# A change to a kernel

A Trainium2 kernel in Tile for eight cores. Each change is traced through the code before it is run; then its result is given, and at the end why.

## The inputs

From the reference program:

~~~python
D_MODEL = 1024
BATCH = 1
SEQ = 1024
DEPTH = 1
CHUNK = 64
Q_BLOCK = 128
SB_HEADS = 8
SB_HEAD_DIM = 64
SB_WIDTH = SB_HEADS * SB_HEAD_DIM
DA_HEADS = 4
DA_HEAD_DIM = 64
DA_V_DIM = 2 * DA_HEAD_DIM
DA_QK_WIDTH = DA_HEADS * 2 * DA_HEAD_DIM
DA_V_WIDTH = DA_HEADS * DA_V_DIM
D_FF = 2816
N_SUB = 3
EPS = 1e-6
NEG = -1e30
IN_SIZES = (SB_WIDTH, SB_WIDTH, SB_WIDTH, DA_QK_WIDTH, DA_QK_WIDTH, DA_V_WIDTH, D_MODEL, D_MODEL)
IN_WIDTH = sum(IN_SIZES)
IN_SPLITS = tuple(int(v) for v in np.cumsum(IN_SIZES)[:-1])
kernel_name = "hybrid_stickbreak_diffattn_macaron_block"
_drawn_inputs = setup_float32
def setup_float32(seed: int = 0) -> dict:
    key = jax.random.key(0)
    ks = jax.random.split(key, 24)
    f32 = jnp.float32
    def dense(k, shape, fan_in):
        return jax.random.normal(k, shape, f32) * fan_in ** -0.5
    L, D, F = DEPTH, D_MODEL, D_FF
    return {
        "x": jax.random.normal(ks[0], (BATCH, SEQ, D), f32),
        "c": jax.random.normal(ks[1], (BATCH, D), f32),
        "w_ada": dense(ks[2], (L, D, N_SUB * 3 * D), D),
        "b_ada": 0.01 * jax.random.normal(ks[3], (L, N_SUB * 3 * D), f32),
        "norm_pre": 1.0 + 0.05 * jax.random.normal(ks[4], (L, N_SUB, D), f32),
        "norm_post": 1.0 + 0.05 * jax.random.normal(ks[5], (L, N_SUB, D), f32),
        "ffn1_w_gate": dense(ks[6], (L, D, F), D),
        "ffn1_w_up": dense(ks[7], (L, D, F), D),
        "ffn1_w_down": dense(ks[8], (L, F, D), F),
        "w_in": dense(ks[9], (L, D, IN_WIDTH), D),
        "da_lambda_q1": 0.1 * jax.random.normal(ks[10], (L, DA_HEAD_DIM), f32),
        "da_lambda_k1": 0.1 * jax.random.normal(ks[11], (L, DA_HEAD_DIM), f32),
        "da_lambda_q2": 0.1 * jax.random.normal(ks[12], (L, DA_HEAD_DIM), f32),
        "da_lambda_k2": 0.1 * jax.random.normal(ks[13], (L, DA_HEAD_DIM), f32),
        "da_subln": 1.0 + 0.05 * jax.random.normal(ks[14], (L, DA_V_DIM), f32),
        "w_branch_sb": dense(ks[15], (L, SB_WIDTH, D), SB_WIDTH),
        "w_branch_da": dense(ks[16], (L, DA_V_WIDTH, D), DA_V_WIDTH),
        "w_out": dense(ks[17], (L, D, D), D),
        "ffn2_w_gate": dense(ks[18], (L, D, F), D),
        "ffn2_w_up": dense(ks[19], (L, D, F), D),
        "ffn2_w_down": dense(ks[20], (L, F, D), F),
    }
def setup_float32(seed=0):
    import zlib
    import numpy as np
    out = dict(_drawn_inputs(seed))
    spreads = {}
    factors = {'b_ada': 3.752,
     'da_lambda_q1': 198.08,
     'da_subln': 3.326,
     'da_lambda_q2': 40.2,
     'da_lambda_k2': 8.0}
    for name, (base, spread) in spreads.items():
        noise = np.random.default_rng([zlib.crc32(name.encode()), seed]).standard_normal(out[name].shape)
        drawn = base * np.exp(spread * noise) if base else spread * noise
        out[name] = __import__('jax').numpy.asarray(drawn.astype(out[name].dtype))
    for name, factor in factors.items():
        out[name] = (out[name] * factor).astype(out[name].dtype)
    return out
def setup_inputs():
    return {k: jnp.asarray(v).astype(jnp.bfloat16) for k, v in setup_float32(0).items()}
~~~

## The kernel

This version passes the check below. Parts that the changes do not touch are left out, as marked.

~~~python
from contextlib import ExitStack
from concourse import mybir
import concourse.bass as bass
from concourse.masks import make_identity
bf = mybir.dt.bfloat16
f32 = mybir.dt.float32
i32 = mybir.dt.int32
A = mybir.AluOpType
AF = mybir.ActivationFunctionType
AX = mybir.AxisListType
EIGHT = ("core_a", "core_b", "hbm")
EPS = 1e-6
CH = [(0, 512), (512, 512)]
MT = [(0, 128), (128, 128), (256, 96)]
NC = 2
TL = [64, 64]
PARTS = [[(0, 64)], [(0, 32), (32, 32)]]
MM = 0.27
def input_shard_spec():
    return {
        "c": (None, EIGHT),
        "w_ada": (None, EIGHT, None),
        "ffn1_w_gate": (None, None, EIGHT),
        "ffn1_w_up": (None, None, EIGHT),
        "ffn1_w_down": (None, EIGHT, None),
        "ffn2_w_gate": (None, None, EIGHT),
        "ffn2_w_up": (None, None, EIGHT),
        "ffn2_w_down": (None, EIGHT, None),
    }
class Weaver:
    def __init__(self):
        self.now = 0.0
        self.tasks = []
        self.events = {}
    def spawn(self, prio, gen, at=0.0):
        self.tasks.append([at, prio, len(self.tasks), gen, None])
    def fire(self, name, delay=0.0):
        self.events[name] = self.now + delay
    def run(self):
        while self.tasks:
            for t in self.tasks:
                if t[4] is not None and t[4] in self.events:
                    t[0] = max(t[0], self.events[t[4]])
                    t[4] = None
            free = [t for t in self.tasks if t[4] is None]
            assert free, [t[4] for t in self.tasks]
            first = min(t[0] for t in free)
            self.now = max(self.now, first)
            t = min((t for t in free if t[0] <= self.now), key=lambda t: (t[1], t[2]))
            try:
                y = next(t[3])
            except StopIteration:
                self.tasks.remove(t)
                continue
            if isinstance(y, str):
                t[4] = y
            else:
                self.now += y[0]
                t[0] = self.now + y[1]
def kernel(tc, ins, outs):
    nc = tc.nc
    fin = [[nc.dram_tensor(f"fin{c}_{h}", [8 * tn, 1024], bf) for h, (_, tn) in enumerate(PARTS[c])] for c in range(NC)]
    wv_ = Weaver()
    fire = wv_.fire
    E = mybir.EngineType
    es = ExitStack()
    with es:
        es.enter_context(tc.manual_schedule(engines={E.PE, E.Activation, E.DVE, E.Pool, E.SP}))
        keep = es.enter_context(tc.sbuf_pool(name="keep", bufs=1))
        tmp = es.enter_context(tc.sbuf_pool(name="tmp", bufs=1))
        ps_mm = es.enter_context(tc.psum_pool(name="ps_mm", bufs=2))
        ps_sc = es.enter_context(tc.psum_pool(name="ps_sc", bufs=2))
        ps_ex = es.enter_context(tc.psum_pool(name="ps_ex", bufs=1))
        ps_sm = es.enter_context(tc.psum_pool(name="ps_sm", bufs=1))
        def sm_tile(shape, dt=f32):
            return ps_sm.tile(list(shape), dt, name="smt", tag="sm")
        def mm_tile(shape=(128, 512), dt=f32):
            return ps_mm.tile(list(shape), dt, name="mmt", tag="mm")
        def ex_tile(shape=(128, 512), dt=f32):
            return ps_ex.tile(list(shape), dt, name="ext", tag="ex")
        def sc_tile(shape=(128, 1024), dt=f32):
            return ps_sc.tile(list(shape), dt, name="sct", tag="sc")
        W = [keep.tile([128, 8, CH[c][1]], bf, name=f"W{c}") for c in range(NC)]
        Z = [keep.tile([128, 8, CH[c][1]], bf, name=f"Z{c}") for c in range(NC)]
        Y = [keep.tile([128, 8, 2 * TL[c]], bf, name=f"Y{c}") for c in range(NC)]
        YS = [keep.tile([128, 8, 2 * TL[c]], bf, name=f"YS{c}") for c in range(NC)]
        U1s = [keep.tile([128, 8, TL[c]], bf, name=f"U1s{c}") for c in range(NC)]
        U2s = [keep.tile([128, 8, TL[c]], bf, name=f"U2s{c}") for c in range(NC)]
        hT = [keep.tile([128, 8, TL[c]], f32, name=f"hT{c}") for c in range(NC)]
        md0s = keep.tile([128, 16], f32, name="md0s")
        md0 = keep.tile([128, 8, 16], f32, name="md0")
        md1s = keep.tile([128, 56], f32, name="md1s")
        md1 = keep.tile([128, 8, 56], f32, name="md1")
# ... lines 94 to 100 left out
        sems = list(cc.sems)
        def send(dst, src, **kw):
            s = sems.pop()
            inc = cc.remote_dma_broadcast_einops(dst, src, remote_sem=s, **kw)
            cc.wait_inc(s, inc, acquire=[dst])
        last = {}
        def mm(*a, **k):
            last["pe"] = nc.tensor.matmul(*a, **k)
            return last["pe"]
        def load(out, in_, gate=None):
            d = nc.sync.dma_start(out=out, in_=in_)
            if gate is not None:
                tc.add_manual_dep(
                    d.ins,
                    gate.ins.name,
                    mybir.DependencyInfo(mybir.DependencyClass.Sync, mybir.DependencyReason.DATA),
                    reason="bulk load behind the exchanges",
                )
        p1 = tc.sbuf_pool(name="p1", bufs=1)
        p1p = p1.__enter__()
        wada0 = p1p.tile([128, 2048], bf, name="wada0")
        wada1 = p1p.tile([128, 7168], bf, name="wada1")
        rows = p1p.tile([128, 128], bf, name="rows")
        half = keep.tile([128, 1], f32, name="half")
# ... lines 125 to 131 left out
        xt = [p1p.tile([128, 2, 1024], bf, name=f"xt{i}") for i in range(4)]
        xs = [xt[i // 2][:, i % 2, :] for i in range(8)]
        def load_x(i):
            load(xt[i][:], ins["x"][0, 256 * i : 256 * i + 256, :].rearrange("(a p) f -> p a f", p=128))
        load_x(0)
        load_x(1)
        def ffn_tiles(n):
            wg = keep.tile([128, 8, 352], bf, name=f"wg{n}", tag="wg")
            wu = keep.tile([128, 8, 352], bf, name=f"wu{n}", tag="wu")
            wd = keep.tile([128, 3, 1024], bf, name=f"wd{n}", tag="wd")
            return wg, wu, wd
        def load_ffn(n, w, i, gate=None):
            if i < 2:
                v = ins[f"ffn{n}_w_{'gate' if i == 0 else 'up'}"][0].rearrange("(k p) f -> p k f", p=128)
                load(w[i][:], v, gate)
            else:
                d = ins[f"ffn{n}_w_down"][0]
                load(w[2][:, 0:2, :], d[0:256, :].rearrange("(k p) f -> p k f", p=128), gate)
                load(w[2][0:96, 2, :], d[256:352, :], gate)
# ... lines 151 to 155 left out
        warm = keep.tile([128, 1], f32, name="warm")
        nc.scalar.activation(warm[:], half[:], AF.Tanh)
        ident = keep.tile([128, 128], bf, name="ident")
        make_identity(nc, ident[:])
        def rsqrt(out, x, n):
            t = tmp.tile([128, n], f32, name="rs_t", tag=f"rs_t{n}", bufs=2)
            nc.vector.tensor_scalar(out.bitcast(i32), x.bitcast(i32), -0.5, 1597463007.0, A.mult, A.add)
            for _ in range(2):
                nc.vector.tensor_tensor(t[:], out, out, A.mult)
                nc.vector.scalar_tensor_tensor(t[:], t[:], -0.5, x, A.mult, A.mult)
                nc.vector.scalar_tensor_tensor(out, t[:], 1.5, out, A.add, A.mult)
        prow = mm_tile((128, 128), bf)
        nc.tensor.transpose(prow[:], rows[:], ident[:])
        cols = keep.tile([128, 128], f32, name="cols")
        nc.vector.tensor_copy(cols[:], prow[:])
        cs = keep.tile([128, 1], f32, name="cs")
        csb = keep.tile([128, 1], bf, name="csb")
        nc.scalar.activation(cs[:], cols[:, 120:121], AF.Tanh, scale=0.5)
        nc.vector.scalar_tensor_tensor(cs[:], cs[:], 1.0, cols[:, 120:121], A.add, A.mult)
        nc.vector.tensor_scalar(csb[:], cs[:], 0.5, None, A.mult)
        pm = ex_tile((128, 16))
        for j in range(16):
# ... lines 178 to 184 left out
        def warm_pe(n):
            p = sm_tile((128, 512))
            for _ in range(n):
                nc.tensor.matmul(p[:], ident[:], wada0[:, 0:512], start=True, stop=True)
        xsq = [p1p.tile([128, 1024], bf, name=f"xsq{j}") for j in range(2)]
        rsx = []
        pt_turn = [0]
        def pt_tile():
            pt_turn[0] += 1
            if pt_turn[0] % 2:
                return mm_tile((128, 512), bf)
            return sc_tile((128, 512), bf)
        def x_squares(h):
            ms = keep.tile([128, 4], f32, name=f"ms{h}")
            rs = keep.tile([128, 4], f32, name=f"rs{h}")
            for i in range(4):
                x_ = xs[4 * h + i]
                if h or i % 2 == 0:
                    nc.scalar.activation(xsq[0][:], x_, AF.Square, scale=1.0 / 32, accum_out=ms[:, i : i + 1])
                else:
                    nc.vector.tensor_tensor_reduce(xsq[1][:], x_, x_, 1.0 / 1024, 0.0, A.mult, A.add, ms[:, i : i + 1])
            nc.vector.tensor_scalar(ms[:], ms[:], EPS, None, A.add)
            rsqrt(rs[:], ms[:], 4)
            for i in range(4):
                x_ = xs[4 * h + i]
                if h:
                    nc.gpsimd.tensor_scalar(x_, x_, rs[:, i : i + 1], None, A.mult)
                elif i == 2:
                    nc.scalar.activation(x_, x_, AF.Copy, scale=rs[:, i : i + 1])
                else:
                    nc.vector.tensor_scalar(x_, x_, rs[:, i : i + 1], None, A.mult)
        def x_transposes(h, fp):
            for f in (2 * fp, 2 * fp + 1):
                pt = pt_tile()
                for i in range(4):
                    nc.tensor.transpose(
                        pt[:, 128 * i : 128 * i + 128], xs[4 * h + i][:, 128 * f : 128 * f + 128], ident[:]
                    )
                if f % 2:
                    nc.scalar.activation(
                        W[h][:, f, :], pt[:], AF.Identity, scale=a0[:, f : f + 1], bias=s0[:, f : f + 1]
                    )
                else:
                    nc.vector.tensor_scalar(W[h][:, f, :], pt[:], a0[:, f : f + 1], s0[:, f : f + 1], A.mult, A.add)
        warm_pe(10)
        x_squares(0)
        red0 = keep.tile([128, 16], f32, name="red0")
        nc.vector.tensor_reduce(red0[:], md0[:].rearrange("p r v -> p v r"), AX.X, A.add)
        a0 = keep.tile([128, 8], f32, name="a0")
        s0 = keep.tile([128, 8], f32, name="s0")
        nc.vector.tensor_tensor(s0[:], red0[:, 0:8], cols[:, 0:8], A.add)
        nc.vector.tensor_tensor(a0[:], red0[:, 8:16], cols[:, 8:16], A.add)
        nc.vector.scalar_tensor_tensor(a0[:], a0[:], 1.0, cols[:, 72:80], A.add, A.mult)
        for fp in range(4):
            x_transposes(0, fp)
        onesD = keep.tile([128, 128], bf, name="onesD")
        onesV = keep.tile([128, 128], bf, name="onesV")
        negm = keep.tile([128, 128], bf, name="negm")
        tab = keep.tile([128, 8, 4], f32, name="tab")
        sel = keep.tile([128, 4], f32, name="sel")
        B = keep.tile([128, 1024], f32, name="B")
        lqk = keep.tile([128, 4, 64], bf, name="lqk")
        subln = keep.tile([128, 1], bf, name="subln")
        coef = keep.tile([128, 1], f32, name="coef")
        sub = keep.tile([128, 1], f32, name="sub")
        def prep1():
            x_squares(1)
            yield 0.0, 11.0
            for fp in range(4):
                x_transposes(1, fp)
                yield 0.6, 0.5
            fire("W1")
        xo = p1p.tile([128, 1024], bf, name="xo")
        wq = keep.tile([128, 8, 128], bf, name="wq")
        wk = keep.tile([128, 8, 128], bf, name="wk")
        wv = keep.tile([128, 8, 192], bf, name="wv")
        wga = keep.tile([128, 8, 1024], bf, name="wga", tag="wga")
        wgd = keep.tile([128, 8, 1024], bf, name="wgd")
        win = ins["w_in"][0].rearrange("(k p) n -> p k n", p=128)
        D = {}
        def loads():
            yield 0.0, 1.0
            for c in range(NC):
                load(
                    xo[c * TL[c] : (c + 1) * TL[c], :],
                    ins["x"][0, bass.ds(pid * TL[c] + CH[c][0], TL[c]), :],
                    last["pe"],
                )
            fire("xo", 4.0)
            for h in range(4):
                load(wada1[:, 1792 * h : 1792 * h + 1792], ins["w_ada"][0, :, 2048 + 1792 * h : 3840 + 1792 * h], last["pe"])
                yield 0.0, 1.6
            fire("wada1", 2.5)
            for dst, off in (
                (wk[:, :, 0:64], o64 + 512),
                (wk[:, :, 64:128], o64 + 2048),
                (wq[:, :, 0:64], o64),
                (wq[:, :, 64:128], o64 + 1536),
                (wv[:, :, 0:64], o64 + 1024),
            ):
                load(dst, win[:, :, bass.ds(off, 64)], last["pe"])
                yield 0.0, 1.8
            load(wv[:, :, 64:192], win[:, :, bass.ds(o128 + 2560, 128)], last["pe"])
            yield 0.0, 1.8
            for t, off in ((wga, 3072), (wgd, 4096)):
                for k in range(0, 8, 2):
                    load(t[:, k : k + 2, :], win[:, k : k + 2, off : off + 1024], last["pe"])
                    yield 0.0, 1.9
            yield "p2"
            for n, w in (("w_branch_sb", D["wsb"]), ("w_branch_da", D["wda"])):
                for k in range(0, 4, 2):
                    load(w[:, k : k + 2], ins[n][0].rearrange("(k p) f -> p k f", p=128)[:, k : k + 2], last["pe"])
                    yield 0.0, 1.9
            yield "ffn11"
            D["w2"] = ffn_tiles(2)
            for i in range(3):
                load_ffn(2, D["w2"], i, last["pe"])
                yield 0.0, 2.5
            fire("w2", 2.0)
            yield "gA1"
            D["wo"] = keep.tile([128, 8, 1024], bf, name="wo", tag="wga")
            for k in range(0, 8, 2):
                load(
                    D["wo"][:, k : k + 2],
                    ins["w_out"][0].rearrange("(k p) f -> p k f", p=128)[:, k : k + 2],
                    last["pe"],
                )
            fire("wo", 4.0)
        def consts():
            nc.vector.memset(onesD[:], 1.0 / 1024)
            nc.vector.memset(onesV[:], 1.0 / 128)
            for j, n in enumerate(("da_lambda_q1", "da_lambda_k1", "da_lambda_q2", "da_lambda_k2")):
                nc.gpsimd.dma_start(out=lqk[:, j, :], in_=ins[n][0:1, :].to_broadcast([128, 64]))
            nc.gpsimd.dma_start(out=subln[:], in_=ins["da_subln"][0].rearrange("(p o) -> p o", o=1))
            yield 0.0, 0.0
            nc.gpsimd.memset(negm[:], 0.0)
            nc.gpsimd.affine_select(
                out=negm[:], in_=negm[:], compare_op=A.is_gt, fill=-1e30, base=0, pattern=[[1, 128]], channel_multiplier=-1
            )
            for r in range(8):
                nc.gpsimd.memset(tab[:, r, 0:1], -8.0 * 2.0 ** (-2.0 * (r // 2 + 1)))
                nc.gpsimd.memset(tab[:, r, 1:2], float(r % 2))
                nc.gpsimd.memset(tab[:, r, 2:3], float(1 - r % 2))
            nc.gpsimd.memset(tab[:, :, 3:4], 0.0)
            nc.gpsimd.iota(B[:].bitcast(i32), pattern=[[1, 1024]], base=-896, channel_multiplier=-1)
            yield 0.0, 6.0
            vpid = nc.vector.partition_id()
            nc.vector.tensor_copy(sel[:], tab[:, bass.ds(vpid, 1), :].rearrange("p o f -> p (o f)"))
            nc.scalar.activation(B[:], B[:].bitcast(i32), AF.Abs)
            yield 0.0, 1.5
            nc.vector.tensor_scalar(B[:], B[:], sel[:, 0:1], None, A.mult)
            nc.vector.memset(B[0:64, 960:1024], -8e30)
            lt = keep.tile([128, 64], f32, name="lt")
            ls = keep.tile([128, 2], f32, name="ls")
            for j in range(2):
                nc.vector.tensor_tensor_reduce(
                    lt[:], lqk[:, 2 * j, :], lqk[:, 2 * j + 1, :], 1.0, 0.0, A.mult, A.add, ls[:, j : j + 1]
                )
            yield 0.0, 1.0
            le = keep.tile([128, 2], f32, name="le")
            nc.scalar.activation(le[:], ls[:], AF.Exp)
            lam = keep.tile([128, 1], f32, name="lam")
            nc.vector.tensor_tensor(lam[:], le[:, 0:1], le[:, 1:2], A.subtract)
            nc.vector.tensor_scalar(lam[:], lam[:], 0.2, sel[:, 1:2], A.add, A.mult)
            nc.vector.tensor_tensor(coef[:], sel[:, 2:3], lam[:], A.subtract)
            nc.vector.tensor_scalar(sub[:], subln[:], 0.8, None, A.mult)
            fire("consts", 0.5)
        def own():
            yield "xo"
            px = ex_tile((128, 8, 128), bf)
            for f in range(8):
                nc.tensor.transpose(px[:, f, :], xo[:, 128 * f : 128 * f + 128], ident[:])
            for c in range(NC):
                nc.vector.tensor_copy(hT[c][:], px[:, :, c * TL[c] : (c + 1) * TL[c]])
            yield 0.7, 0.0
        G, av, sv = [], [a0], [s0[:]]
        def modul():
            yield "xo"
            yield "wada1"
            pm1 = ex_tile((128, 56))
            for j in range(56):
                mm(pm1[:, j : j + 1], wada1[:, 128 * j : 128 * j + 128], csb[:], start=True, stop=True)
            nc.vector.tensor_copy(md1s[:], pm1[:])
            send(md1[:], md1s[:], repeat="R p v -> S p R v")
            yield 3.0, 4.0
            mdb = keep.tile([128, 56], f32, name="mdb")
            nc.vector.tensor_reduce(mdb[:], md1[:].rearrange("p r v -> p v r"), AX.X, A.add)
            nc.vector.tensor_tensor(mdb[:], mdb[:], cols[:, 16:72], A.add)
            def vec(v):
                return mdb[:, 8 * (v - 2) : 8 * (v - 2) + 8]
            for i in range(3):
                g = keep.tile([128, 8], f32, name=f"G{i}")
                nc.vector.scalar_tensor_tensor(
                    g[:], vec(3 * i + 2), 0.5, cols[:, 96 + 8 * i : 104 + 8 * i], A.mult, A.mult
                )
                G.append(g)
            for i in (1, 2):
                a = keep.tile([128, 8], f32, name=f"a{i}")
                nc.vector.scalar_tensor_tensor(
                    a[:], vec(3 * i + 1), 1.0, cols[:, 72 + 8 * i : 80 + 8 * i], A.add, A.mult
                )
                av.append(a)
                sv.append(vec(3 * i))
            fire("mod", 2.0)
        def swap():
            yield "W1"
            yield "mod"
            p1.__exit__(None, None, None)
            p2 = es.enter_context(tc.sbuf_pool(name="p2", bufs=1, reuse_waits="tile"))
            D["p2"] = p2
            D["wsb"] = p2.tile([128, 4, 1024], bf, name="wsb")
            D["wda"] = p2.tile([128, 4, 1024], bf, name="wda")
            D["QT"] = p2.tile([128, 1024], bf, name="QT")
            D["KT"] = p2.tile([128, 1024], bf, name="KT")
            D["V"] = p2.tile([128, 8, 256], bf, name="V")
            fire("p2")
        def bc8(v, n):
            return v.rearrange("p (f o) -> p f o", o=1).to_broadcast([128, 8, n])
        def bct(v, n, m=8):
            return v.rearrange("p (o t) -> p o t", o=1).to_broadcast([128, m, n])
        def ffn(n, c, rhs, need, parts, dst):
            for e in need:
                yield e
            wg, wu, wd = w1 if n == 1 else D["w2"]
            T = CH[c][1]
            hs = []
            for m0, m in MT:
                pg = mm_tile()
                for k in range(8):
                    mm(pg[0:m, 0:T], wg[:, k, m0 : m0 + m], rhs(k), start=k == 0, stop=k == 7)
                th = tmp.tile([128, T], f32, name="th", bufs=2)
                nc.scalar.activation(th[0:m], pg[0:m, 0:T], AF.Tanh, scale=0.5)
                nc.vector.scalar_tensor_tensor(th[0:m], th[0:m], 1.0, pg[0:m, 0:T], A.add, A.mult)
                yield 8 * MM, 0.0
                pu = mm_tile()
                for k in range(8):
                    mm(pu[0:m, 0:T], wu[:, k, m0 : m0 + m], rhs(k), start=k == 0, stop=k == 7)
                hh = tmp.tile([128, T], bf, name="hh", bufs=3)
                nc.vector.scalar_tensor_tensor(hh[0:m], th[0:m], 0.5, pu[0:m, 0:T], A.mult, A.mult)
                hs.append(hh)
                yield 8 * MM, 0.0
            tn = parts[0][1]
            nb = 512 // (8 * tn)
            S = keep.tile([128, len(parts), 8, 8, tn], bf, name="S", tag="S")
            for h, (lo, _) in enumerate(parts):
                for f0 in range(0, 8, nb):
                    odd = (f0 // nb) % 2
                    pd = (mm_tile if odd else sc_tile)((128, nb, 8, tn))
                    for b in range(nb):
                        f = f0 + b
                        for k, (m0, m) in enumerate(MT):
                            mm(
                                pd[:, b],
                                wd[0:m, k, 128 * f : 128 * f + 128],
                                hs[k][0:m].rearrange("p (s t) -> p s t", s=8)[:, :, lo : lo + tn],
                                start=k == 0,
                                stop=k == 2,
                            )
                    o = S[:, h, :, f0 : f0 + nb, :]
                    src = pd[:].rearrange("p b s t -> p s b t")
                    if odd:
                        nc.scalar.copy(o, src)
                    else:
                        nc.vector.tensor_copy(o, src)
                    yield 3 * MM, 0.0
                d = dst[:] if len(parts) == 1 else dst[:, :, 8 * lo : 8 * lo + 8 * tn]
                send(d, S[:, h].rearrange("p s f t -> p s (f t)"), rearrange="R p S n -> S p R n")
                fire(f"F{n}{c}{h}", 0.6 + 0.06 * tn + 0.8)
            fire(f"ffn{n}{c}")
        def psum_sum(R, n):
            p = ex_tile()
            for r in range(8):
                mm(p[:, 0:n], ident[:], R[:, r], start=r == 0, stop=r == 7)
            return p
        def meansq_mm(sq, tl):
            pss = ex_tile((128, tl))
            for f in range(8):
                mm(pss[:], onesD[:], sq[:, f, :], start=f == 0, stop=f == 7)
            ms = tmp.tile([128, tl], f32, name="msq", tag=f"msq{tl}", bufs=2)
            nc.vector.tensor_scalar(ms[:], pss[:], EPS, None, A.add)
            rs = tmp.tile([128, tl], f32, name="rsq", tag=f"rsq{tl}", bufs=2)
            rsqrt(rs[:], ms[:], tl)
            return rs
        def square(src, scale, tl):
            sq = tmp.tile([128, 8, tl], bf, name="sq", tag="sq", bufs=3)
            nc.scalar.activation(sq[:].rearrange("p f t -> p (f t)"), src, AF.Square, scale=scale)
            return sq
        def post(p, i, h, scale, tl, out, cost):
            n = 8 * tl
            yg = tmp.tile([128, 8, tl], f32, name="yg", tag="yg", bufs=2)
            sq = square(p[:, 0:n], scale, tl)
            nc.vector.tensor_tensor(
                yg[:], p[:, 0:n].rearrange("p (f t) -> p f t", f=8), bc8(G[i][:], tl), A.mult
            )
            yield cost, 1.0
            rs = meansq_mm(sq, tl)
            nc.vector.tensor_tensor(yg[:], yg[:], bct(rs[:], tl), A.mult)
            nc.vector.tensor_tensor(out, h, yg[:], A.add)
        def pre(i, c, dst):
            tl = TL[c]
            sq = square(hT[c][:].rearrange("p f t -> p (f t)"), 1.0, tl)
            ua = tmp.tile([128, 8, tl], f32, name="ua", tag="ua", bufs=2)
            nc.gpsimd.tensor_tensor(ua[:], hT[c][:], bc8(av[i][:], tl), A.mult)
            yield 0.4, 4.8
            rs = meansq_mm(sq, tl)
            nc.vector.tensor_tensor(ua[:], ua[:], bct(rs[:], tl), A.mult)
            nc.vector.tensor_tensor(dst[:], ua[:], bc8(sv[i], tl), A.add)
            yield 0.4, 0.0
        def rhs0(c):
            return lambda k: W[c][:, k, :]
        def rhsg(t, c):
            v = t[:].rearrange("p r (f t) -> p r f t", f=8)
            return lambda k: v[:, :, k, :]
        def exchange1(c):
            yield f"F1{c}0"
            yield "mod"
            p = psum_sum(Z[c], 8 * TL[c])
            yield from post(p, 0, hT[c][:], 1.0, TL[c], hT[c][:], 8 * MM)
            yield from pre(1, c, U1s[c])
            send(W[c][:], U1s[c][:].rearrange("p f t -> p (f t)"), repeat="R p n -> S p R n")
            fire(f"U1s{c}", 3.5)
            fire(f"U1{c}", 3.5 + 3.6)
        TG = [[keep.tile([128, 8 * TL[c]], f32, name=f"tg{c}{b}") for b in range(2)] for c in range(NC)]
        def gates(c):
            yield f"U1s{c}"
            for br, w in enumerate((wga, wgd)):
                pg = mm_tile()
                tl = TL[c]
                for f in range(8):
                    for k in range(8):
                        mm(
                            pg[:, f * tl : (f + 1) * tl],
                            w[:, k, 128 * f : 128 * f + 128],
                            U1s[c][:, k, :],
                            start=k == 0,
                            stop=k == 7,
                        )
                nc.scalar.activation(TG[c][br][:], pg[:, 0 : 8 * tl], AF.Tanh, scale=0.5)
                if br == 0:
                    fire(f"gA{c}", 0.0)
                yield 2.4, 0.0
            fire(f"g{c}")
        def attention(c):
            t0, T = CH[c]
            nr = 128 // TL[c]
            nq = T // 128
            yield f"U1{c}"
            yield "p2"
            yield "consts"
# ... lines 534 to 538 left out
            def u_copy(i):
                uc = p2.tile([128, 8, nr, TL[c]], bf, name="uc", tag="row", bufs=4)
                nc.vector.tensor_copy(uc[:], Wv[:, :, nr * i : nr * i + nr, :])
                return uc
            ucs = [u_copy(0)]
            for w, dst, eng in ((wk, KT, 0), (wq, QT, 1)):
# ... lines 545 to 547 left out
                if eng:
                    nc.scalar.copy(dst[:, t0 : t0 + T], p[:, 0:T])
                else:
                    nc.vector.tensor_copy(dst[:, t0 : t0 + T], p[:, 0:T])
                yield 8 * MM, 0.0
            def v_proj(i):
                uc = ucs.pop()
                if i + 1 < nq:
                    ucs.append(u_copy(i + 1))
                p = mm_tile((128, 192))
                for k in range(8):
                    mm(p[:], uc[:, k].rearrange("p r t -> p (r t)"), wv[:, k, :], start=k == 0, stop=k == 7)
                kt = t0 // 128 + i
                nc.vector.tensor_scalar(V[:, kt, 0:64], p[:, 0:64], sel[:, 2:3], None, A.mult)
                nc.vector.tensor_scalar(V[:, kt, 64:128], p[:, 0:64], sel[:, 1:2], None, A.mult)
                nc.scalar.copy(V[:, kt, 128:256], p[:, 64:192])
            def scores(i):
                qt = t0 // 128 + i
                N = 128 * (qt + 1)
                qs = slice(128 * qt, 128 * qt + 128)
                pz = sc_tile()
                for n0 in range(0, N, 512):
                    n1 = min(N, n0 + 512)
                    end = n1 == N
                    mm(pz[:, n0:n1], QT[0:64, qs], KT[0:64, n0:n1], start=True, stop=not end, skip_group_check=True)
                    if end:
                        mm(pz[:, N - 128 : N], negm[:], ident[:], start=False, stop=True, skip_group_check=True)
                t = p2.tile([128, 1025], f32, name="t", bufs=2)
# ... lines 576 to 581 left out
                mx = tmp.tile([128, 1], f32, name="mx", bufs=3)
# ... lines 583 to 586 left out
                pe = p2.tile([128, 1024], bf, name="pe", tag="row", bufs=4)
                sm = tmp.tile([128, 1], f32, name="sm", bufs=3)
# ... lines 589 to 592 left out
                w = p2.tile([128, 1024], bf, name="w", tag="row", bufs=4)
# ... lines 594 to 597 left out
            def turn(i, src, a):
                nb = t0 // 128 + i + 1
                ptp = mm_tile((128, 8, 128), bf)
                for b in range(nb):
                    nc.tensor.transpose(ptp[:, b, :], src[:, 128 * b : 128 * b + 128], ident[:])
                wT = p2.tile([128, 8, 128], bf, name=f"wT{a}", bufs=1)
                nc.scalar.copy(wT[:, 0:nb, :], ptp[:, 0:nb, :])
                return wT
            def values(i, wTs):
                nb = t0 // 128 + i + 1
                po = sm_tile((128, 2, nr, TL[c]))
                for a, wT in wTs:
                    for b in range(nb):
                        mm(po[:, a], V[:, b, 128 * a : 128 * a + 128], wT[:, b, :], start=b == 0, stop=b == nb - 1)
                nc.vector.tensor_copy(
                    YS[c][:, nr * i : nr * i + nr, :].rearrange("p s (a t) -> p s a t", a=2),
                    po[:].rearrange("p a s t -> p s a t"),
                )
            def size(i):
                return (t0 // 128 + i + 1) / 8.0
# ... lines 618 to 640 left out
        def mix(c):
# ... lines 642 to 647 left out
            ya = tmp.tile([128, 4, tl], bf, name="ya")
            yd = tmp.tile([128, 4, tl], f32, name="yd")
            nc.vector.tensor_tensor(yd[:], Yv[:, :, 0, tl:], Yv[:, :, 1, tl:], A.add)
            sq = tmp.tile([128, 4, tl], bf, name="sqd")
# ... lines 652 to 656 left out
            ms = tmp.tile([128, 4 * tl], f32, name="msd")
            nc.vector.tensor_scalar(ms[:], pss[:, 0 : 4 * tl], EPS, None, A.add)
            rs = tmp.tile([128, 4 * tl], f32, name="rsd")
            rsqrt(rs[:], ms[:], 4 * tl)
            ydn = tmp.tile([128, 4, tl], bf, name="ydn")
            nc.vector.scalar_tensor_tensor(
                ydn[:], yd[:], sub[:], rs[:].rearrange("p (a t) -> p a t", a=4), A.mult, A.mult
            )
            yield f"g{c}"
            mg = tmp.tile([128, n], f32, name="mg")
            mgb = tmp.tile([128, 8, tl], bf, name="mgb")
            for br, (w, y) in enumerate(((D["wsb"], ya), (D["wda"], ydn))):
# ... lines 669 to 678 left out
                        )
                if br == 0:
                    nc.vector.scalar_tensor_tensor(mg[:], tg[:], 1.0, pb[:, 0:n], A.add, A.mult)
                    yield 1.2, 1.0
                else:
                    nc.vector.scalar_tensor_tensor(tg[:], tg[:], 1.0, pb[:, 0:n], A.add, A.mult)
                    nc.vector.tensor_tensor(mgb[:].rearrange("p f t -> p (f t)"), mg[:], tg[:], A.add)
                    yield 1.2, 1.5
            yield "wo"
            pz = ex_tile()
            for f in range(8):
                for k in range(8):
                    mm(
                        pz[:, f * tl : (f + 1) * tl],
                        D["wo"][:, k, 128 * f : 128 * f + 128],
                        mgb[:, k, :],
                        start=k == 0,
                        stop=k == 7,
                    )
            fire(f"mix{c}")
            yield from post(pz, 1, hT[c][:], 0.5, tl, hT[c][:], 2.4)
            yield from pre(2, c, U2s[c])
            send(Z[c][:], U2s[c][:].rearrange("p f t -> p (f t)"), repeat="R p n -> S p R n")
            fire(f"U2{c}", 3.5 + 3.6)
        def final(c, h):
            lo, tn = PARTS[c][h]
            n = 8 * tn
            yield f"F2{c}{h}"
            src = W[c][:] if len(PARTS[c]) == 1 else W[c][:, :, 8 * lo : 8 * lo + n]
            p = psum_sum(src, n)
            hb = tmp.tile([128, 8, tn], bf, name="hb", tag="hb")
            yield from post(p, 2, hT[c][:, :, lo : lo + tn], 1.0, tn, hb[:], 8 * MM * tn / 64)
            yield 0.4, 4.0
            pt = ex_tile((tn, 1024), bf)
            for f in range(8):
                nc.tensor.transpose(pt[:, 128 * f : 128 * f + 128], hb[:, f, :], ident[:])
            FS = tmp.tile([tn, 1024], bf, name="FS", tag="FS")
            nc.vector.tensor_copy(FS[:], pt[:])
            send(fin[c][h][:, :], FS[:], repeat="R t f -> S (R t) f")
            t0, T = CH[c]
            o = outs[0][0, t0 : t0 + T, :].rearrange("(r t) f -> r t f", r=8)[:, lo : lo + tn, :]
            nc.sync.dma_start(out=o, in_=fin[c][h][:, :].rearrange("(r t) f -> r t f", r=8))
            yield 0.6, 0.0
        sp = wv_.spawn
        sp(0, loads())
        sp(1, prep1(), 4.0)
        sp(2, consts(), 1.0)
        sp(2, own())
        sp(1, modul())
        sp(0, swap())
        sp(5, ffn(1, 0, rhs0(0), [], PARTS[0], Z[0]))
        sp(5, ffn(1, 1, rhs0(1), ["W1", "ffn10"], PARTS[0], Z[1]))
        for c in range(NC):
            sp(1, exchange1(c))
            sp(3, gates(c))
            sp(2, attention(c))
            sp(2, mix(c))
        sp(6, ffn(2, 0, rhsg(Z[0], 0), ["ffn11", "w2", "U20"], PARTS[0], W[0]))
        sp(6, ffn(2, 1, rhsg(Z[1], 1), ["ffn20", "w2", "U21"], PARTS[1], W[1]))
        for c in range(NC):
            for h in range(len(PARTS[c])):
                sp(1, final(c, h))
        wv_.run()
~~~

## The check

Each version is built for the chip and then run in the instruction-level simulator with its race detector on. The run must end, and the outputs must be finite and agree with the reference within bounds. A version can fail by a data race, a semaphore race, a deadlock, NaN or inf, wrong values, a read of memory that it has not written, or a refusal by the build. The simulator fills memory that was never written with NaN and refuses most reads of bytes that still belong to an earlier tile. Tile gives a tile its slot at its first write; tiles of one tag take their slots in the order in which the code first writes them, while other ready work may be reordered; a deadlock over slots is found when the kernel is built.

## Change 1, to the kernel above

~~~diff
--- before.py
+++ after.py
@@ -10,11 +10,12 @@
 AX = mybir.AxisListType
 EIGHT = ("core_a", "core_b", "hbm")
 EPS = 1e-6
-CH = [(0, 512), (512, 512)]
+CH = [(0, 512), (512, 256), (768, 256)]
 MT = [(0, 128), (128, 128), (256, 96)]
-NC = 2
-TL = [64, 64]
-PARTS = [[(0, 64)], [(0, 32), (32, 32)]]
+NC = len(CH)
+TL = [t // 8 for _, t in CH]
+TO = [t // 8 for t, _ in CH]
+PARTS = [[(0, t)] for t in TL]
 MM = 0.27
 def input_shard_spec():
     return {
@@ -158,7 +159,7 @@
         ident = keep.tile([128, 128], bf, name="ident")
         make_identity(nc, ident[:])
         def rsqrt(out, x, n):
-            t = tmp.tile([128, n], f32, name="rs_t", tag=f"rs_t{n}", bufs=2)
+            t = tmp.tile([128, n], f32, name="rs_t", tag="rs_s" if n <= 64 else "rs_l", bufs=2 if n <= 64 else 1)
             nc.vector.tensor_scalar(out.bitcast(i32), x.bitcast(i32), -0.5, 1597463007.0, A.mult, A.add)
             for _ in range(2):
                 nc.vector.tensor_tensor(t[:], out, out, A.mult)
@@ -195,39 +196,42 @@
                 return mm_tile((128, 512), bf)
             return sc_tile((128, 512), bf)
         def x_squares(h):
+            tiles = [CH[h][0] // 128 + i for i in range(CH[h][1] // 128)]
             ms = keep.tile([128, 4], f32, name=f"ms{h}")
             rs = keep.tile([128, 4], f32, name=f"rs{h}")
-            for i in range(4):
-                x_ = xs[4 * h + i]
+            n = len(tiles)
+            for i in range(n):
+                x_ = xs[tiles[i]]
                 if h or i % 2 == 0:
                     nc.scalar.activation(xsq[0][:], x_, AF.Square, scale=1.0 / 32, accum_out=ms[:, i : i + 1])
                 else:
                     nc.vector.tensor_tensor_reduce(xsq[1][:], x_, x_, 1.0 / 1024, 0.0, A.mult, A.add, ms[:, i : i + 1])
-            nc.vector.tensor_scalar(ms[:], ms[:], EPS, None, A.add)
-            rsqrt(rs[:], ms[:], 4)
-            for i in range(4):
-                x_ = xs[4 * h + i]
-                if h:
-                    nc.gpsimd.tensor_scalar(x_, x_, rs[:, i : i + 1], None, A.mult)
-                elif i == 2:
+            if h:
+                yield 0.0, 2.5
+            nc.vector.tensor_scalar(ms[:, 0:n], ms[:, 0:n], EPS, None, A.add)
+            rsqrt(rs[:, 0:n], ms[:, 0:n], n)
+            for i in range(n):
+                x_ = xs[tiles[i]]
+                if i == 2:
                     nc.scalar.activation(x_, x_, AF.Copy, scale=rs[:, i : i + 1])
                 else:
                     nc.vector.tensor_scalar(x_, x_, rs[:, i : i + 1], None, A.mult)
-        def x_transposes(h, fp):
-            for f in (2 * fp, 2 * fp + 1):
-                pt = pt_tile()
-                for i in range(4):
-                    nc.tensor.transpose(
-                        pt[:, 128 * i : 128 * i + 128], xs[4 * h + i][:, 128 * f : 128 * f + 128], ident[:]
-                    )
-                if f % 2:
-                    nc.scalar.activation(
-                        W[h][:, f, :], pt[:], AF.Identity, scale=a0[:, f : f + 1], bias=s0[:, f : f + 1]
-                    )
-                else:
-                    nc.vector.tensor_scalar(W[h][:, f, :], pt[:], a0[:, f : f + 1], s0[:, f : f + 1], A.mult, A.add)
+        def x_transposes(h, f):
+            t0, T = CH[h]
+            pt = pt_tile()
+            for i in range(T // 128):
+                nc.tensor.transpose(
+                    pt[:, 128 * i : 128 * i + 128], xs[t0 // 128 + i][:, 128 * f : 128 * f + 128], ident[:]
+                )
+            if f % 2:
+                nc.scalar.activation(
+                    W[h][:, f, :], pt[:, 0:T], AF.Identity, scale=a0[:, f : f + 1], bias=s0[:, f : f + 1]
+                )
+            else:
+                nc.vector.tensor_scalar(W[h][:, f, :], pt[:, 0:T], a0[:, f : f + 1], s0[:, f : f + 1], A.mult, A.add)
         warm_pe(10)
-        x_squares(0)
+        for _ in x_squares(0):
+            pass
         red0 = keep.tile([128, 16], f32, name="red0")
         nc.vector.tensor_reduce(red0[:], md0[:].rearrange("p r v -> p v r"), AX.X, A.add)
         a0 = keep.tile([128, 8], f32, name="a0")
@@ -235,8 +239,8 @@
         nc.vector.tensor_tensor(s0[:], red0[:, 0:8], cols[:, 0:8], A.add)
         nc.vector.tensor_tensor(a0[:], red0[:, 8:16], cols[:, 8:16], A.add)
         nc.vector.scalar_tensor_tensor(a0[:], a0[:], 1.0, cols[:, 72:80], A.add, A.mult)
-        for fp in range(4):
-            x_transposes(0, fp)
+        for f in range(8):
+            x_transposes(0, f)
         onesD = keep.tile([128, 128], bf, name="onesD")
         onesV = keep.tile([128, 128], bf, name="onesV")
         negm = keep.tile([128, 128], bf, name="negm")
@@ -247,13 +251,15 @@
         subln = keep.tile([128, 1], bf, name="subln")
         coef = keep.tile([128, 1], f32, name="coef")
         sub = keep.tile([128, 1], f32, name="sub")
-        def prep1():
-            x_squares(1)
-            yield 0.0, 11.0
-            for fp in range(4):
-                x_transposes(1, fp)
-                yield 0.6, 0.5
-            fire("W1")
+        def prep():
+            for c in range(1, NC):
+                yield from x_squares(c)
+                yield 0.0, 2.5
+                for f in range(8):
+                    x_transposes(c, f)
+                    if f % 2:
+                        yield 0.3, 1.2
+                fire(f"W{c}")
         xo = p1p.tile([128, 1024], bf, name="xo")
         wq = keep.tile([128, 8, 128], bf, name="wq")
         wk = keep.tile([128, 8, 128], bf, name="wk")
@@ -266,7 +272,7 @@
             yield 0.0, 1.0
             for c in range(NC):
                 load(
-                    xo[c * TL[c] : (c + 1) * TL[c], :],
+                    xo[TO[c] : TO[c] + TL[c], :],
                     ins["x"][0, bass.ds(pid * TL[c] + CH[c][0], TL[c]), :],
                     last["pe"],
                 )
@@ -295,7 +301,7 @@
                 for k in range(0, 4, 2):
                     load(w[:, k : k + 2], ins[n][0].rearrange("(k p) f -> p k f", p=128)[:, k : k + 2], last["pe"])
                     yield 0.0, 1.9
-            yield "ffn11"
+            yield f"ffn1{NC - 1}"
             D["w2"] = ffn_tiles(2)
             for i in range(3):
                 load_ffn(2, D["w2"], i, last["pe"])
@@ -355,7 +361,7 @@
             for f in range(8):
                 nc.tensor.transpose(px[:, f, :], xo[:, 128 * f : 128 * f + 128], ident[:])
             for c in range(NC):
-                nc.vector.tensor_copy(hT[c][:], px[:, :, c * TL[c] : (c + 1) * TL[c]])
+                nc.vector.tensor_copy(hT[c][:], px[:, :, TO[c] : TO[c] + TL[c]])
             yield 0.7, 0.0
         G, av, sv = [], [a0], [s0[:]]
         def modul():
@@ -387,7 +393,7 @@
                 sv.append(vec(3 * i))
             fire("mod", 2.0)
         def swap():
-            yield "W1"
+            yield f"W{NC - 1}"
             yield "mod"
             p1.__exit__(None, None, None)
             p2 = es.enter_context(tc.sbuf_pool(name="p2", bufs=1, reuse_waits="tile"))
@@ -402,27 +408,33 @@
             return v.rearrange("p (f o) -> p f o", o=1).to_broadcast([128, 8, n])
         def bct(v, n, m=8):
             return v.rearrange("p (o t) -> p o t", o=1).to_broadcast([128, m, n])
-        def ffn(n, c, rhs, need, parts, dst):
+        def ffn(n, c, rhs, need, dst):
             for e in need:
                 yield e
             wg, wu, wd = w1 if n == 1 else D["w2"]
             T = CH[c][1]
+            parts = PARTS[c] if n == 2 else [(0, TL[c])]
+            cost = T / 512 * MM
             hs = []
             for m0, m in MT:
                 pg = mm_tile()
                 for k in range(8):
                     mm(pg[0:m, 0:T], wg[:, k, m0 : m0 + m], rhs(k), start=k == 0, stop=k == 7)
+                    if k == 3 and T > 256:
+                        yield 4 * cost, 0.0
                 th = tmp.tile([128, T], f32, name="th", bufs=2)
                 nc.scalar.activation(th[0:m], pg[0:m, 0:T], AF.Tanh, scale=0.5)
                 nc.vector.scalar_tensor_tensor(th[0:m], th[0:m], 1.0, pg[0:m, 0:T], A.add, A.mult)
-                yield 8 * MM, 0.0
+                yield (4 if T > 256 else 8) * cost, 0.0
                 pu = mm_tile()
                 for k in range(8):
                     mm(pu[0:m, 0:T], wu[:, k, m0 : m0 + m], rhs(k), start=k == 0, stop=k == 7)
+                    if k == 3 and T > 256:
+                        yield 4 * cost, 0.0
                 hh = tmp.tile([128, T], bf, name="hh", bufs=3)
                 nc.vector.scalar_tensor_tensor(hh[0:m], th[0:m], 0.5, pu[0:m, 0:T], A.mult, A.mult)
                 hs.append(hh)
-                yield 8 * MM, 0.0
+                yield (4 if T > 256 else 8) * cost, 0.0
             tn = parts[0][1]
             nb = 512 // (8 * tn)
             S = keep.tile([128, len(parts), 8, 8, tn], bf, name="S", tag="S")
@@ -446,7 +458,7 @@
                         nc.scalar.copy(o, src)
                     else:
                         nc.vector.tensor_copy(o, src)
-                    yield 3 * MM, 0.0
+                    yield 3 * MM * nb * tn / 64, 0.0
                 d = dst[:] if len(parts) == 1 else dst[:, :, 8 * lo : 8 * lo + 8 * tn]
                 send(d, S[:, h].rearrange("p s f t -> p s (f t)"), rearrange="R p S n -> S p R n")
                 fire(f"F{n}{c}{h}", 0.6 + 0.06 * tn + 0.8)
@@ -460,9 +472,9 @@
             pss = ex_tile((128, tl))
             for f in range(8):
                 mm(pss[:], onesD[:], sq[:, f, :], start=f == 0, stop=f == 7)
-            ms = tmp.tile([128, tl], f32, name="msq", tag=f"msq{tl}", bufs=2)
+            ms = tmp.tile([128, tl], f32, name="msq", tag="msq", bufs=2)
             nc.vector.tensor_scalar(ms[:], pss[:], EPS, None, A.add)
-            rs = tmp.tile([128, tl], f32, name="rsq", tag=f"rsq{tl}", bufs=2)
+            rs = tmp.tile([128, tl], f32, name="rsq", tag="rsq", bufs=2)
             rsqrt(rs[:], ms[:], tl)
             return rs
         def square(src, scale, tl):
@@ -499,11 +511,11 @@
             yield f"F1{c}0"
             yield "mod"
             p = psum_sum(Z[c], 8 * TL[c])
-            yield from post(p, 0, hT[c][:], 1.0, TL[c], hT[c][:], 8 * MM)
+            yield from post(p, 0, hT[c][:], 1.0, TL[c], hT[c][:], 8 * MM * TL[c] / 64)
             yield from pre(1, c, U1s[c])
             send(W[c][:], U1s[c][:].rearrange("p f t -> p (f t)"), repeat="R p n -> S p R n")
-            fire(f"U1s{c}", 3.5)
-            fire(f"U1{c}", 3.5 + 3.6)
+            fire(f"U1s{c}", 2.5)
+            fire(f"U1{c}", 3.5 + 0.7 + 2.9 * TL[c] / 64)
         TG = [[keep.tile([128, 8 * TL[c]], f32, name=f"tg{c}{b}") for b in range(2)] for c in range(NC)]
         def gates(c):
             yield f"U1s{c}"
@@ -522,7 +534,7 @@
                 nc.scalar.activation(TG[c][br][:], pg[:, 0 : 8 * tl], AF.Tanh, scale=0.5)
                 if br == 0:
                     fire(f"gA{c}", 0.0)
-                yield 2.4, 0.0
+                yield 2.4 * tl / 64, 0.0
             fire(f"g{c}")
         def attention(c):
             t0, T = CH[c]
@@ -549,7 +561,7 @@
                     nc.scalar.copy(dst[:, t0 : t0 + T], p[:, 0:T])
                 else:
                     nc.vector.tensor_copy(dst[:, t0 : t0 + T], p[:, 0:T])
-                yield 8 * MM, 0.0
+                yield 8 * MM * T / 512, 0.0
             def v_proj(i):
                 uc = ucs.pop()
                 if i + 1 < nq:
@@ -679,11 +691,11 @@
                         )
                 if br == 0:
                     nc.vector.scalar_tensor_tensor(mg[:], tg[:], 1.0, pb[:, 0:n], A.add, A.mult)
-                    yield 1.2, 1.0
+                    yield 1.2 * tl / 64, 1.0
                 else:
                     nc.vector.scalar_tensor_tensor(tg[:], tg[:], 1.0, pb[:, 0:n], A.add, A.mult)
                     nc.vector.tensor_tensor(mgb[:].rearrange("p f t -> p (f t)"), mg[:], tg[:], A.add)
-                    yield 1.2, 1.5
+                    yield 1.2 * tl / 64, 1.5
             yield "wo"
             pz = ex_tile()
             for f in range(8):
@@ -696,10 +708,10 @@
                         stop=k == 7,
                     )
             fire(f"mix{c}")
-            yield from post(pz, 1, hT[c][:], 0.5, tl, hT[c][:], 2.4)
+            yield from post(pz, 1, hT[c][:], 0.5, tl, hT[c][:], 2.4 * tl / 64)
             yield from pre(2, c, U2s[c])
             send(Z[c][:], U2s[c][:].rearrange("p f t -> p (f t)"), repeat="R p n -> S p R n")
-            fire(f"U2{c}", 3.5 + 3.6)
+            fire(f"U2{c}", 3.5 + 0.7 + 2.9 * TL[c] / 64)
         def final(c, h):
             lo, tn = PARTS[c][h]
             n = 8 * tn
@@ -721,21 +733,22 @@
             yield 0.6, 0.0
         sp = wv_.spawn
         sp(0, loads())
-        sp(1, prep1(), 4.0)
+        sp(1, prep(), 4.0)
         sp(2, consts(), 1.0)
         sp(2, own())
         sp(1, modul())
         sp(0, swap())
-        sp(5, ffn(1, 0, rhs0(0), [], PARTS[0], Z[0]))
-        sp(5, ffn(1, 1, rhs0(1), ["W1", "ffn10"], PARTS[0], Z[1]))
+        sp(5, ffn(1, 0, rhs0(0), [], Z[0]))
+        for c in range(1, NC):
+            sp(5, ffn(1, c, rhs0(c), [f"W{c}", f"ffn1{c - 1}"], Z[c]))
         for c in range(NC):
             sp(1, exchange1(c))
+            sp(2, attention(c))
             sp(3, gates(c))
-            sp(2, attention(c))
-            sp(2, mix(c))
-        sp(6, ffn(2, 0, rhsg(Z[0], 0), ["ffn11", "w2", "U20"], PARTS[0], W[0]))
-        sp(6, ffn(2, 1, rhsg(Z[1], 1), ["ffn20", "w2", "U21"], PARTS[1], W[1]))
+            sp(3, mix(c))
+        for c in range(NC):
+            sp(6, ffn(2, c, rhsg(Z[c], c), [f"ffn2{c - 1}" if c else f"ffn1{NC - 1}", "w2", f"U2{c}"], W[c]))
         for c in range(NC):
             for h in range(len(PARTS[c])):
-                sp(1, final(c, h))
+                sp(7, final(c, h))
         wv_.run()
~~~

### Trace

1. The diff, hunk by hunk.
- Constants: `CH` becomes three chunks, so `NC`=3, `TL`=[64,32,32], `TO`=[0,64,96], one part per chunk.
- `rsqrt`: tag `rs_s` (2 slots) for n up to 64, else `rs_l` (1 slot).
- `x_squares` becomes a generator over 4, 2 and 2 row tiles; the Pool scaling moves to DVE.
- `x_transposes` handles one f per call; `prep` covers chunks 1 and 2 and fires `W1`, `W2`.
- `loads`, `own`: `xo` and `px` offsets by `TO`; the w2 wait becomes `ffn12`. The line `yield "gA1"` is unchanged.
- `swap` waits for `W2`.
- `ffn`: parts chosen inside, and a yield after k=3 when T is 512.
- `meansq_mm`: tags merged to `msq`, `rsq`.
- `exchange1`, `gates`, `attention`, `mix`: costs and delays only.
- Spawns: three chunks, new priorities, finals at 7.

2. Shapes. `xo` gets rows 0..63, 64..95 and 96..127: all 128 written, and `px` is cut at the same places. `pid * TL[c] + CH[c][0]` for core 7, c=2 gives 7*32+768=992, and 992+32=1024. In bounds.

3. `x_squares(1)`: tiles 4 and 5; c=2: tiles 6 and 7. Only `ms[:, 0:2]` is written, and the EPS add and `rsqrt` now read `0:n`, so the unwritten columns 2 and 3 are never read. For c=0, `if h: yield` is skipped and the `for _` loop drains the generator. `pt[:, 0:T]` with T=256 reads exactly the two transposed blocks. Closed.

4. Down projection for c=1. tn=32 gives nb=512//256=2; f0 runs 0,2,4,6. `pd` is [128,2,8,32] fp32 = 2 KiB, one bank. Could the second group's start clear the first? The PSUM page of the Trainium skill says a start clears written bits over the bank, not data. Group b=0 has issued all three matmuls before b=1 starts, so nothing is left to accumulate. `S` is then sent as 256 columns into `Z[1]` of 256 columns.

5. `final` with tn=32: `pt` is 32x1024 bf16, 2 KiB, one bank; `fin` has 256 rows; the output slice takes lo=0 and 32 tokens from each of eight groups. Chunk 0 has tn=64, with `hb` [128,8,64]. The names `F200`, `F210` and `F220` are fired by `ffn(2,..)`. Closed.

6. `attention`: nr=128//32=4, nq=2, t0//128=4 and 6. `nr*i` is 0 then 4, covering all eight ranks of `YS`. KT and V columns for 768..1023 are written by c=2; it reads 512..767 from c=1, whose event `U11` comes earlier at the same priority with a lower index. Lines 534 to 538 and 618 to 640 are left out, so ordering beyond that is not judged.

7. Sends. Previously: 2 for modulation, 2 each for ffn1, U1, Y and U2, 3 for ffn2, 3 for finals: 16 if one send per Y. Now 2+3*6=20. `sems.pop()` needs 20 entries; lines 94 to 100 are left out, and nothing printed fixes the length of `cc.sems`. Open, not a finding.

8. The yield at k==3. Does another task take both `mm` slots while `pg` or `pu` is half accumulated? Walking the weaver: prep writes one `mm` tile per step (the other transpose goes to `sc`). Around 11.8 to 16.5 the gap in the third `pu` of `ffn(1,0)` can hold prep, then `modul` (3.0), then prep again: two `mm` tiles. The first takes the slot left by the third `pg`. The second needs either that slot again or the one of the half-built `pu`. Slots come from a free pool and a tile is released after all its accessors. The first prep tile is transposed and evacuated by DVE or ACT without needing `pu`, so it frees a slot. A cycle would need strict rotation, which is not stated. The bank of `pu` is not touched by the interleaved matmuls, so its accumulation survives.

9. `yield "gA1"` then `wo` with `tag="wga"`. With three chunks `gates(2)` also reads `wga` in br 0. `gA1` is fired by `gates(1)`; `loads` at priority 0 resumes about 7.5 after `ffn12`, whereas `U1s2` needs about 3.3 for F, some 7.5 of post and pre, and 2.5: about 13.5. So the `wo` loads are written in the code before `gates(2)` reads `wga`. Are those reads of overwritten bytes?

10. A tile's release depends on all its accessors, and `wo` gets its slot at its first write. The later matmuls of `gates(2)` belong to `wga`, so the four `wo` loads on SP wait for them instead of overwriting. That excludes a stale read, and raises a cycle: do PE matmuls that use `wo` precede `gates(2)` in PE order?

11. Weaver estimate: `ffn10` ends near 25, `U10` near 47, `ffn12` near 68, so `gates(2)` is ready near 82. `attention(0)` runs from 47 through four blocks, then its Y exchange, then the two branch products of `mix(0)` with yields, before `yield "wo"`; that lands near 90. `gates(2)` at priority 3 yields to attention but fills its gaps. So its br 0 normally precedes the `wo` matmuls in PE order. Meanwhile SP holds only `wo` and later the final stores, none needed by `gates(2)`. The cycle does not close on this estimate, though some attention costs are unseen.

12. Remote overwrites. The U1 exchange writes `W[c]` only after `psum_sum(Z[c])`, which needs every peer's ffn1 on that chunk; `ffn2` writes `W[c]` after its reads of `Z[c]`, whose U2 data follows every peer's attention and mix on c. `U2` into `Z[c]` follows every peer's `psum_sum`, since each peer's U1 came after it. Ordered per chunk as the names state.

13. Tags. `rs_l` with one slot: `rs_t` is produced and consumed on DVE within one call without a yield, so one slot cannot block. `msq` and `rsq` have two slots sized to 64 columns and are likewise used up at once. `W`, `Z`, `hT` and `TG` keep the same totals, and the merged tags shrink `tmp`; space does not grow appreciably.

14. Weighing. No certain fault. The riskiest new access is the `wga` read by `gates(2)` after `wo` is issued on its slot; it is held by the release rule together with `gates(2)` standing before `mix(0)`'s `wo` matmuls on PE. The main doubt is a deadlock over slots there or at the mid-group yield; second, the semaphore count. Forecast: a pass, with limited confidence.

Verdict before the run: it passes the check (chance of passing: 55 in 100).

### Result

The version deadlocked.

~~~text
concourse.bass_interp.DeadlockException: Deadlock detected!
Tile ext_3117 (needed by I-3118, InstMatmult from kernel.py::726) is waiting for a slot of tag 'ex' of pool 'ps_ex' (bufs=1); all of that tag's slots are held by ext_3095.
Tile hb_3032 (needed by I-3094, InstTensorTensor from kernel.py::494) is waiting for a slot of tag 'hb' (without tag= or offset=, a tile's tag is its name) of pool 'tmp' (bufs=1); all of that tag's slots are held by hb_3018.
If the tiles on a line above must be live at the same time, raise bufs= for their tag or give some of them another tag.
Core 0, ins I-3105, InstTensorScalarPtr from kernel.py::476 deadlocked waiting for instruction I-3094, InstTensorTensor from kernel.py::494 to start in instruction I-3105
Core 0, ins I-3108, InstTensorScalarPtr from kernel.py::163 deadlocked waiting for instruction I-3105, InstTensorScalarPtr from kernel.py::476 to complete in instruction I-3108
Core 0, ins I-3109, InstTensorTensor from kernel.py::165 deadlocked waiting for instruction I-3108, InstTensorScalarPtr from kernel.py::163 to complete in instruction I-3109
Core 0, ins I-3110, InstTensorScalarPtr from kernel.py::166 deadlocked waiting for instruction I-3105, InstTensorScalarPtr from kernel.py::476 to complete in instruction I-3110
Core 0, ins I-3110, InstTensorScalarPtr from kernel.py::166 deadlocked waiting for instruction I-3109, InstTensorTensor from kernel.py::165 to complete in instruction I-3110
Core 0, ins I-3111, InstTensorScalarPtr from kernel.py::167 deadlocked waiting for instruction I-3109, InstTensorTensor from kernel.py::165 to complete in instruction I-3111
Core 0, ins I-3111, InstTensorScalarPtr from kernel.py::167 deadlocked waiting for instruction I-3108, InstTensorScalarPtr from kernel.py::163 to complete in instruction I-3111
Core 0, ins I-3111, InstTensorScalarPtr from kernel.py::167 deadlocked waiting for instruction I-3110, InstTensorScalarPtr from kernel.py::166 to complete in instruction I-3111
[cut]
~~~

## Trying a fix

`hb` has one slot. `final` writes it in `post`'s last add, yields `0.4, 4.0`, then transposes it. Under `sp(7, final(c, h))` all finals run once the ffn tasks are done. Counting tiles and instructions back from 3118 gives the order: both halves of `final(0)`'s post (`hb_3018`), with `final(1)`'s first half between; `final(2)`'s first half; `final(1)`'s second half, ending in I-3094; `final(2)`'s second half; `final(0)`'s transposes. I-3094 needs a slot for `hb_3032`. I-3105, the read of `final(2)`'s `ext_3095`, is behind it on DVE. The transposes that free `hb_3018` need `ext_3117`, hence `ext_3095`'s slot. The message is cut after I-3111. A second `hb` slot frees I-3094 and keeps the priority. `yg` has two slots and `FS` is used up without a yield.

~~~diff
--- before.py
+++ after.py
@@ -719,5 +719,5 @@
             src = W[c][:] if len(PARTS[c]) == 1 else W[c][:, :, 8 * lo : 8 * lo + n]
             p = psum_sum(src, n)
-            hb = tmp.tile([128, 8, tn], bf, name="hb", tag="hb")
+            hb = tmp.tile([128, 8, tn], bf, name="hb", tag="hb", bufs=2)
             yield from post(p, 2, hT[c][:, :, lo : lo + tn], 1.0, tn, hb[:], 8 * MM * tn / 64)
             yield 0.4, 4.0
~~~

I-3094 gets the second slot, so I-3105 reads `ext_3095` and `ext_3117` gets its bank. `final(2)`'s add still waits for `final(0)`'s transposes, but these need only reads that stand before it on DVE. The slot costs 1 KiB per partition; the merged `rs_t`, `msq` and `rsq` tags released more. Tracing got past every `sems.pop()`. What remains is whatever the build's stop hid, such as a race or wrong values. Chance of passing: 85 in 100.

The patched version passed the check.

The run confirms that a second `hb` slot removes the deadlock, and the patched version passes the check; it was not run on a chip. The three finals still overlap at priority 7, no ordering is added, and the price is 1 KiB per partition in `tmp`. It does not prove the recounted order or that the new priority alone set the fault off. Two slots are shown enough for three finals only: a fourth chunk or part needs a new count.

## Why change 1 failed

The deciding rule is that DVE runs its hand-ordered instructions in that order, so an add that waits for a slot also holds back every read behind it. The message shows this with its words "to start". The cycle needs two one-slot tags, `hb` and `ex`, and a third final, whose mean square takes the `ex` bank behind the blocked add.

Before the change finals had priority 1 and likely no more than two were between their yields at once. With two alone, the second one's `pss` is read before its own blocked add, so the bank is free for the first one's transposes.

On a chip. The build stops while the instructions are being ordered, so no program exists and nothing reaches a chip.

The trace in hindsight. Step 5 checked only the shapes of `final` ("`hb` [128,8,64]") and the names of its events, and closed. Step 13 went through the tags that the change renamed, of which only `rs_l` has one slot, and skipped the one-slot `hb` and `ex`; step 1's "finals at 7" was never followed up. No step interleaved the finals, so step 14's "No certain fault" did not hold.

Taking the first two events as ready when `ffn(2,2)` ends, the weaver's times show the overlap. Final 0 writes `hb` at 3.24 and resumes at 7.64; final 1 writes at 4.72; final 2 runs its mean square at 5.72.

In the kernel before the change, by the same costs, final 0 reaches its transposes about 12.8 after its last send of `ffn(2,0)`, less than the 13 of the next chunk's gate and up products. That is why likely only two overlapped.

Step 14 ranked the `wga` slot, the mid-group yield and the semaphore count as the doubts. The patched version keeps all three unchanged and passes, so none is this fault.

To carry over. When a change adds tasks or changes their priority or timing in a hand-ordered schedule, interleave all of them across each yield. For every tag written before a yield and read after it, count the tiles that can be live at once against its slots. Where the slots are fewer, check whether a blocked write can stall the in-order engine that must free a slot of another full tag.
